# A change to a kernel

A Trainium2 kernel in Tile. Each change is traced through the code before it is run; then its result is given, and at the end why.

## The inputs

From the reference program:

~~~python
D_MODEL = 1024
BATCH = 1
SEQ = 1024
DEPTH = 1
HGRN_EXPAND = 128
HGRN_WIDTH = D_MODEL
HGRN_HEADS = HGRN_WIDTH // HGRN_EXPAND
HGRN_HEAD_V = HGRN_WIDTH // HGRN_HEADS
HGRN_CHUNK = 16
POOL_WINDOWS = (2, 4, 8, 16)
POOL_GROUPS = len(POOL_WINDOWS)
POOL_WIDTH = D_MODEL
POOL_GROUP_DIM = POOL_WIDTH // POOL_GROUPS
D_FF = 4 * D_MODEL
IN_COLS = 4 * HGRN_WIDTH + POOL_WIDTH + 2 * D_MODEL
DEEPNORM_ALPHA = (2.0 * DEPTH) ** 0.25
DEEPNORM_BETA = (8.0 * DEPTH) ** -0.25
LN_EPS = 1e-5
RMS_EPS = 1e-6
kernel_name = "hgrn2_multiscale_pool_gated_hybrid_deepnorm"
_drawn_inputs = setup_inputs
def setup_inputs(seed: int = 0) -> dict:
    key = jax.random.key(seed)
    ks = jax.random.split(key, 15)
    f32 = jnp.float32
    nrm = lambda k, s: jax.random.normal(k, s, f32)
    return {
        "x": nrm(ks[0], (BATCH, SEQ, D_MODEL)),
        "w_in": nrm(ks[1], (DEPTH, D_MODEL, IN_COLS)) * D_MODEL ** -0.5,
        "lb_logits": nrm(ks[2], (DEPTH + 1, HGRN_WIDTH)) * 0.5,
        "hgrn_norm_g": 1.0 + 0.05 * nrm(ks[3], (DEPTH, HGRN_WIDTH)),
        "w_a": nrm(ks[4], (DEPTH, HGRN_WIDTH, D_MODEL)) * HGRN_WIDTH ** -0.5,
        "w_pool": nrm(ks[5], (DEPTH, POOL_GROUPS, POOL_GROUP_DIM, POOL_GROUP_DIM)) * POOL_GROUP_DIM ** -0.5,
        "pool_scale": 1.0 + 0.05 * nrm(ks[6], (DEPTH, POOL_WIDTH)),
        "w_out": nrm(ks[7], (DEPTH, D_MODEL, D_MODEL)) * (D_MODEL ** -0.5) * DEEPNORM_BETA,
        "ln1_g": 1.0 + 0.05 * nrm(ks[8], (DEPTH, D_MODEL)),
        "ln1_b": 0.02 * nrm(ks[9], (DEPTH, D_MODEL)),
        "w_up": nrm(ks[10], (DEPTH, D_MODEL, D_FF)) * D_MODEL ** -0.5,
        "w_down": nrm(ks[11], (DEPTH, D_FF, D_MODEL)) * (D_FF ** -0.5) * DEEPNORM_BETA,
        "ln2_g": 1.0 + 0.05 * nrm(ks[12], (DEPTH, D_MODEL)),
        "ln2_b": 0.02 * nrm(ks[13], (DEPTH, D_MODEL)),
    }
def setup_inputs(seed=0):
    import zlib
    import numpy as np
    out = dict(_drawn_inputs(seed))
    spreads = {}
    factors = {'lb_logits': 6.24, 'hgrn_norm_g': 8.0, 'pool_scale': 4.593, 'ln1_b': 2.727, 'ln2_b': 2.755}
    for name, (base, spread) in spreads.items():
        noise = np.random.default_rng([zlib.crc32(name.encode()), seed]).standard_normal(out[name].shape)
        drawn = base * np.exp(spread * noise) if base else spread * noise
        out[name] = __import__('jax').numpy.asarray(drawn.astype(out[name].dtype))
    for name, factor in factors.items():
        out[name] = (out[name] * factor).astype(out[name].dtype)
    return out
~~~

## The kernel

This version passes the check below.

~~~python
import math
from contextlib import ExitStack, nullcontext
import concourse.bass as bass
import concourse.tile as tile
from concourse import mybir
from concourse.masks import make_identity
from concourse._compat import with_exitstack
F32 = mybir.dt.float32
F32R = mybir.dt.float32r
U32 = mybir.dt.uint32
AF = mybir.ActivationFunctionType
ALU = mybir.AluOpType
_TC = dict(schedule_with_timeline_sim=True)
P = 128
S = 1024
D = 1024
FF = 4096
KT = D // P
HEADS = 8
HALF = 512
CH = HALF // P
SUB = 16
NB = HALF // SUB
HALO = 16
WINDOWS = (2, 4, 8, 16)
ALPHA = 2.0 ** 0.25
LN_EPS = 1e-5
RMS_EPS = 1e-6
QSCALE = float(P) ** -0.5
PSUM = bass.MemoryType.PSUM
@with_exitstack
def tile_hybrid_block(
    ctx: ExitStack,
    tc: tile.TileContext,
    x: bass.AP,
    w_in: bass.AP,
    lb_logits: bass.AP,
    hgrn_norm_g: bass.AP,
    w_a: bass.AP,
    w_pool: bass.AP,
    pool_scale: bass.AP,
    w_out: bass.AP,
    ln1_g: bass.AP,
    ln1_b: bass.AP,
    w_up: bass.AP,
    w_down: bass.AP,
    ln2_g: bass.AP,
    ln2_b: bass.AP,
    out: bass.AP,
):
    nc = tc.nc
    V, A, G, PE = nc.vector, nc.scalar, nc.gpsimd, nc.tensor
    x2, out2 = x[0], out[0]
    w_in, w_a, w_out, w_up, w_down, w_pool = (
        t[0] for t in (w_in, w_a, w_out, w_up, w_down, w_pool)
    )
    const = ctx.enter_context(tc.tile_pool(name="const", bufs=1))
    act = ctx.enter_context(tc.tile_pool(name="act", bufs=42))
    wp = ctx.enter_context(tc.tile_pool(name="wp", bufs=3))
    rows = ctx.enter_context(tc.tile_pool(name="rows", bufs=8))
    pp = ctx.enter_context(tc.tile_pool(name="pp", bufs=4, space=PSUM))
    seq = [0]
    def nm(s):
        seq[0] += 1
        return f"{s}_{seq[0]}"
    def act_tile():
        return act.tile([P, HALF], F32R, tag="act", name=nm("act"))
    def ps_tile(tag="pj", bufs=4):
        return pp.tile([P, HALF], F32, tag=tag, name=nm("ps_" + tag), bufs=bufs)
    def f(t):
        return t.bitcast(F32)
    def load_weight(src, shape, pool=None, tag="", bufs=3, urgent=True):
        n = shape[0] * shape[1]
        pool = pool or wp
        with tc.high_priority() if urgent else nullcontext():
            raw = wp.tile([P, 1024], F32, tag="raw", name=nm("raw"), bufs=2)
            hi = pool.tile([P, 1024], F32R, tag=tag + "wh", name=nm("wh"), bufs=bufs)
            lo = pool.tile([P, 1024], F32R, tag=tag + "wl", name=nm("wl"), bufs=bufs)
            nc.sync.dma_start(out=raw[:, :n].rearrange("p (a b) -> p a b", b=shape[1]), in_=src)
            A.copy(hi[:, :n], raw[:, :n])
            V.tensor_sub(lo[:, :n], raw[:, :n], f(hi[:, :n]))
        return tuple(t[:, :n].rearrange("p (a b) -> p a b", b=shape[1]) for t in (hi, lo))
    def load_cols(src, c0, kt=KT, ncols=P, **kw):
        return load_weight(src[:, c0 : c0 + ncols].rearrange("(k p) c -> p k c", p=P), (kt, ncols), **kw)
    def load_rows(src, r0, **kw):
        return load_weight(src[r0 : r0 + P, :].rearrange("p (k c) -> p k c", c=HALF), (2, HALF), **kw)
    def mm3(ps, terms):
        n = len(terms)
        for i, (wh, wl, xh, xl) in enumerate(terms):
            PE.matmul(ps, wh, xh, start=i == 0, stop=False)
            PE.matmul(ps, wh, xl, start=False, stop=False)
            PE.matmul(ps, wl, xh, start=False, stop=i == n - 1)
    def split_act(src):
        hi, lo = act_tile(), act_tile()
        A.copy(hi, src)
        V.tensor_sub(lo, src, f(hi))
        return hi, lo
    ident = const.tile([P, P], F32, name="ident")
    make_identity(nc, ident)
    cmask = const.tile([P, P], F32, name="cmask")
    G.memset(cmask, 1.0)
    G.affine_select(
        out=cmask, in_=cmask, compare_op=ALU.is_ge, fill=0.0, base=0,
        pattern=[[1, P]], channel_multiplier=-1,
    )
    starts = const.tile([P, NB, SUB], F32, name="starts")
    G.memset(starts, 0.0)
    G.memset(starts[:, :, 0:1], 1.0)
    eps_rms = const.tile([P, 1], F32, name="eps_rms")
    G.memset(eps_rms, RMS_EPS)
    eps_ln = const.tile([P, 1], F32, name="eps_ln")
    G.memset(eps_ln, LN_EPS)
    inv_n = const.tile([P, HALO], F32, name="inv_n")
    for i in range(HALO):
        G.memset(inv_n[:, i : i + 1], 1.0 / (i + 1))
    att = [const.tile([P, CH, P], F32, name=f"att{i}") for i in range(2)]
    for t in att:
        G.memset(t, 0.0)
    xh = [[None] * KT for _ in range(2)]
    xl = [[None] * KT for _ in range(2)]
    def split_x(u, rt, th, tl, step=CH, banks=False):
        for k in range(KT):
            th[u][k], tl[u][k] = act_tile(), act_tile()
        for c0 in range(0, CH, step):
            w = slice(c0 * P, (c0 + step) * P)
            for k in range(KT):
                ps = ps_tile("hg" if k % 2 and banks else "tr", 2)
                for c in range(c0, c0 + step):
                    PE.transpose(ps[:, c * P : (c + 1) * P], rt[c][:, k * P : (k + 1) * P], ident)
                A.copy(th[u][k][:, w], ps[:, w])
                V.tensor_sub(tl[u][k][:, w], ps[:, w], f(th[u][k][:, w]))
    rt = []
    for t in range(8):
        rt.append(rows.tile([P, D], F32, tag="rows", name=nm("xr")))
        nc.sync.dma_start(out=rt[t], in_=x2[t * P : (t + 1) * P, :])
        if t == 0:
            early = {D: load_cols(w_in, D, urgent=False)}
    split_x(0, rt[:CH], xh, xl, 2, True)
    early[0] = load_cols(w_in, 0, urgent=False)
    split_x(1, rt[CH:], xh, xl, CH, True)
    prm_r = const.tile([32, P], F32, name="prm_r")
    nc.sync.dma_start(out=prm_r[0:16, :], in_=lb_logits.rearrange("l (j p) -> (l j) p", p=P))
    nc.sync.dma_start(out=prm_r[16:24, :], in_=hgrn_norm_g[0].rearrange("(j p) -> j p", p=P))
    nc.sync.dma_start(out=prm_r[24:32, :], in_=pool_scale[0].rearrange("(j p) -> j p", p=P))
    prm = const.tile([P, 32], F32, name="prm")
    ps = ps_tile("tr", 2)
    PE.transpose(ps[:, 0:32], prm_r, ident[0:32, 0:32])
    V.tensor_copy(prm, ps[:, 0:32])
    g_col, pscale = prm[:, 16:24], prm[:, 24:32]
    lb = const.tile([P, 8], F32, name="lb")
    one_lb = const.tile([P, 8], F32, name="one_lb")
    e01 = const.tile([P, 16], F32, name="e01")
    V.tensor_max(lb, prm[:, 0:8], prm[:, 8:16])
    V.tensor_sub(e01[:, 0:8], prm[:, 0:8], lb)
    V.tensor_sub(e01[:, 8:16], prm[:, 8:16], lb)
    A.activation(e01, e01, AF.Exp)
    V.tensor_add(lb, e01[:, 0:8], e01[:, 8:16])
    V.reciprocal(lb, lb)
    V.tensor_mul(lb, lb, e01[:, 0:8])
    V.tensor_scalar(one_lb, lb, -1.0, 1.0, ALU.mult, ALU.add)
    with tc.tile_pool(name="tmp", bufs=1) as tmp:
        def tt(tag, bufs=1):
            return tmp.tile([P, HALF], F32, tag=tag, name=nm(tag), bufs=bufs)
        def tw(tag, bufs=1):
            return tmp.tile([P, HALO + HALF], F32, tag=tag, name=nm(tag), bufs=bufs)
        def small(tag, shape, bufs=2):
            return tmp.tile(shape, F32, tag=tag, name=nm(tag), bufs=bufs)
        def project(c0, evac):
            wh, wl = early[c0] if c0 in early else load_cols(w_in, c0)
            for u in range(2):
                ps = ps_tile()
                n = HALF // 2 if c0 == D and u == 0 else HALF
                for w in (slice(i, i + n) for i in range(0, HALF, n)):
                    mm3(ps[:, w], [(wh[:, k], wl[:, k], xh[u][k][:, w], xl[u][k][:, w]) for k in range(KT)])
                with tc.high_priority():
                    evac(u, ps)
        def head_inputs(h):
            fs, qs, og = [], [], []
            def ev_f(u, ps):
                t = tw("sig", 4)[:, :HALF]
                A.activation(t, ps, AF.Sigmoid)
                V.tensor_scalar(t, t, one_lb[:, h : h + 1], lb[:, h : h + 1], ALU.mult, ALU.add)
                fs.append(t)
            def ev_q(u, ps):
                t = tt("q", 3)
                A.activation(t, ps, AF.Sigmoid)
                V.scalar_tensor_tensor(t, ps, QSCALE, t, ALU.mult, ALU.mult)
                qs.append(t)
            def ev_og(u, ps):
                t = tt("og", 3)
                A.activation(t, ps, AF.Sigmoid)
                og.append(t)
            project(1 * D + h * P, ev_f)
            project(0 * D + h * P, ev_q)
            project(3 * D + h * P, ev_og)
            return fs, qs, og
        def pair_values(h):
            ws = [
                load_weight(
                    w_in[k4 * P : (k4 + 4) * P, 2 * D + h * P : 2 * D + (h + 2) * P].rearrange("(k p) c -> p k c", p=P),
                    (4, 2 * P),
                )
                for k4 in (0, 4)
            ]
            vs = []
            for u in range(2):
                v = tmp.tile([P, CH, 2, P], F32, tag="v", name=nm("v"), bufs=3)
                vs.append(v)
                for c2 in range(0, CH, 2):
                    ps = ps_tile()
                    for c in range(2):
                        w = slice((c2 + c) * P, (c2 + c + 1) * P)
                        mm3(ps[:, c * 2 * P : (c + 1) * 2 * P], [
                            (xh[u][k][:, w], xl[u][k][:, w], *(wt[:, k % 4] for wt in ws[k // 4])) for k in range(KT)
                        ])
                    with tc.high_priority():
                        A.copy(v[:, c2 : c2 + 2].rearrange("p c h d -> p (c h d)"), ps)
            return vs
        def blk(t):
            return t.rearrange("p (b s) -> p b s", s=SUB)
        def pair(t):
            return t.rearrange("p (b e s) -> p b e s", e=2, s=SUB)
        def half64(t, e):
            return t.rearrange("p (c e b s) -> p c e b s", e=2, b=2, s=2 * SUB)[:, :, e]
        def bc(a, shape):
            return a.unsqueeze(len(a.shape)).to_broadcast(shape)
        def hgrn(h, u, ft, q, v, og, state):
            fd = tt("tA")
            V.tensor_tensor_scan(fd, starts.rearrange("p b s -> p (b s)"), ft, 1.0, ALU.max, ALU.mult)
            V.tensor_scalar(ft, ft, -1.0, 1.0, ALU.mult, ALU.add)
            k = ft
            r = tt("tC")
            V.reciprocal(r, fd)
            T = small("T", [P, NB])
            G.tensor_copy(T, blk(fd)[:, :, SUB - 1])
            T2 = T.rearrange("p (b e) -> p b e", e=2)
            p32 = small("p32", [P, CH, 4])
            p32f = p32.rearrange("p c b -> p (c b)")
            G.tensor_mul(p32f, T2[:, :, 0], T2[:, :, 1])
            p64 = small("p64", [P, CH, 2])
            p32p = p32f.rearrange("p (b e) -> p b e", e=2)
            G.tensor_mul(p64.rearrange("p c e -> p (c e)"), p32p[:, :, 0], p32p[:, :, 1])
            dec = small("dec", [P, CH])
            G.tensor_mul(dec, p64[:, :, 0], p64[:, :, 1])
            eq = small("eq", [P, CH, 4])
            G.memset(eq[:, :, 0:1], 1.0)
            G.tensor_copy(eq[:, :, 1], p32[:, :, 0])
            G.tensor_copy(eq[:, :, 2], p64[:, :, 0])
            G.tensor_mul(eq[:, :, 3], p64[:, :, 0], p32[:, :, 2])
            ek = small("ek", [P, CH, 4])
            G.memset(ek[:, :, 3:4], 1.0)
            G.tensor_copy(ek[:, :, 2], p32[:, :, 3])
            G.tensor_copy(ek[:, :, 1], p64[:, :, 1])
            G.tensor_mul(ek[:, :, 0], p64[:, :, 1], p32[:, :, 1])
            V.tensor_mul(q, q, fd)
            kc = tt("tD")
            V.tensor_mul(kc, k, r)
            kr = tt("tE")
            V.tensor_mul(blk(kr), blk(kc), bc(T, [P, NB, SUB]))
            V.tensor_copy(pair(kc)[:, :, 0], pair(kr)[:, :, 0])
            qc = tt("tF")
            V.tensor_copy(pair(qc)[:, :, 1], pair(q)[:, :, 1])
            V.tensor_mul(
                pair(qc)[:, :, 0], pair(q)[:, :, 0],
                bc(pair(r)[:, :, 0, SUB - 1], [P, NB // 2, SUB]),
            )
            V.tensor_mul(pair(q)[:, :, 1], pair(q)[:, :, 1], bc(T2[:, :, 0], [P, NB // 2, SUB]))
            V.tensor_mul(pair(kr)[:, :, 0], pair(kr)[:, :, 0], bc(T2[:, :, 1], [P, NB // 2, SUB]))
            q64 = tmp.tile([P, CH, 2, 32], F32, tag="q64", name=nm("q64"))
            k64 = tmp.tile([P, CH, 2, 32], F32, tag="k64", name=nm("k64"))
            V.tensor_copy(q64[:, :, 0], half64(q, 1)[:, :, 0])
            V.tensor_mul(q64[:, :, 1], half64(q, 1)[:, :, 1], bc(p32[:, :, 2], [P, CH, 32]))
            V.tensor_copy(k64[:, :, 1], half64(kr, 0)[:, :, 1])
            V.tensor_mul(k64[:, :, 0], half64(kr, 0)[:, :, 0], bc(p32[:, :, 1], [P, CH, 32]))
            qi = tt("tA")
            b32 = lambda t: t.rearrange("p (b s) -> p b s", s=32)
            V.tensor_mul(b32(qi), b32(q), bc(eq.rearrange("p c b -> p (c b)"), [P, 16, 32]))
            ke = tt("tC")
            V.tensor_mul(b32(ke), b32(kr), bc(ek.rearrange("p c b -> p (c b)"), [P, 16, 32]))
            pt = ps_tile("tr", 2)
            for c in range(CH):
                PE.transpose(pt[:, c * P : (c + 1) * P], ke[:, c * P : (c + 1) * P], ident)
            ket = tt("tH")
            A.copy(ket, pt)
            ds = ps_tile("hg", 2)
            for c in range(CH):
                PE.matmul(ds[:, c * P : (c + 1) * P], ket[:, c * P : (c + 1) * P], v[:, c, h % 2], start=True, stop=True)
            st = tt("st", 2)
            for c in range(CH):
                o = st[:, c * P : (c + 1) * P]
                if state is None and c == 0:
                    V.tensor_copy(o, ds[:, 0:P])
                else:
                    prev = state[:, 3 * P :] if c == 0 else st[:, (c - 1) * P : c * P]
                    V.scalar_tensor_tensor(o, prev, dec[:, c : c + 1], ds[:, c * P : (c + 1) * P], ALU.mult, ALU.add)
            sc = ps_tile("hg", 2)
            for c in range(CH):
                w = slice(c * P, (c + 1) * P)
                PE.matmul(sc[:, w], kc[:, w], qc[:, w], start=True, stop=True)
            for c in range(CH):
                PE.matmul(
                    sc[0:64, c * P + 64 : (c + 1) * P],
                    k64[:, c].rearrange("p a b -> p (a b)"),
                    q64[:, c].rearrange("p a b -> p (a b)"),
                    start=True, stop=True,
                )
            for c in range(CH):
                for b in (0, 2):
                    lo = c * P + b * 32
                    PE.matmul(
                        sc[b * 32 : b * 32 + 32, lo + 32 : lo + 64],
                        kr[:, lo : lo + 32], q[:, lo + 32 : lo + 64], start=True, stop=True,
                    )
            at = att[(2 * h + u) % 2]
            V.copy_predicated(
                at, cmask.bitcast(U32).unsqueeze(1).to_broadcast([P, CH, P]),
                sc.rearrange("p (c t) -> p c t", t=P),
            )
            o = ps_tile("hg", 2)
            for c in range(CH):
                w = slice(c * P, (c + 1) * P)
                first = state is None and c == 0
                PE.matmul(o[:, w], at[:, c], v[:, c, h % 2], start=True, stop=first)
                if not first:
                    prev = state[:, 3 * P :] if c == 0 else st[:, (c - 1) * P : c * P]
                    PE.matmul(o[:, w], qi[:, w], prev, start=False, stop=True)
            ss = small("ss", [P, CH])
            on = tt("tH")
            for c in range(CH):
                w = slice(c * P, (c + 1) * P)
                A.activation(on[:, w], o[:, w], AF.Square, accum_out=ss[:, c : c + 1])
            A.activation(ss, ss, AF.Sqrt, bias=eps_rms, scale=1.0 / P)
            V.reciprocal(ss, ss)
            for c in range(CH):
                w = slice(c * P, (c + 1) * P)
                A.activation(on[:, w], o[:, w], AF.Copy, scale=ss[:, c : c + 1])
            pt = ps_tile("tr", 2)
            for c in range(CH):
                PE.transpose(pt[:, c * P : (c + 1) * P], on[:, c * P : (c + 1) * P], ident)
            V.scalar_tensor_tensor(og, pt, g_col[:, h : h + 1], og, ALU.mult, ALU.mult)
            return st, split_act(og)
        m = [None] * 8
        def apply_w_a(hp, parts):
            ws = [load_rows(w_a, (hp + i) * P) for i in range(2)]
            for j in range(8):
                if m[j] is None:
                    m[j] = rows.tile([P, S], F32, tag="rows", name=nm("m"))
            for u in range(2):
                for j in range(8):
                    ps = ps_tile()
                    mm3(ps, [
                        (*(w[:, j // CH, j % CH * P : (j % CH + 1) * P] for w in ws[i]), *parts[hp + i][u])
                        for i in range(2)
                    ])
                    mu = m[j][:, u * HALF : (u + 1) * HALF]
                    if hp == 0:
                        A.copy(mu, ps)
                    else:
                        V.tensor_add(mu, mu, ps)
        nxt = head_inputs(0)
        vs_nxt = pair_values(0)
        parts = {}
        for h in range(HEADS):
            fs, qs, og = nxt
            if h % 2 == 0:
                vs = vs_nxt
            state, parts[h] = None, []
            for u in range(2):
                state, hl = hgrn(h, u, fs[u], qs[u], vs[u], og[u], state)
                parts[h].append(hl)
            if h + 1 < HEADS:
                nxt = head_inputs(h + 1)
                if h % 2:
                    vs_nxt = pair_values(h + 1)
            if h >= 2 and h % 2 == 0:
                apply_w_a(h - 2, parts)
        def pool_inputs(g):
            pv = [[None, None], [None, None]]
            for i in range(2):
                def ev_pv(u, ps):
                    t = tw("sig", 4)
                    if u == 0:
                        G.memset(t[:, 0:HALO], 0.0)
                    else:
                        G.tensor_copy(t[:, 0:HALO], pv[i][0][:, HALF:])
                    A.copy(t[:, HALO:], ps)
                    pv[i][u] = t
                project(4 * D + (2 * g + i) * P, ev_pv)
            return pv
        pv = pool_inputs(0)
        apply_w_a(6, parts)
        merged = [[None] * KT for _ in range(2)]
        for g, win in enumerate(WINDOWS):
            if g:
                pv = pool_inputs(g)
            pl = [[None, None], [None, None]]
            for u in range(2):
                for i in range(2):
                    cur = pv[i][u]
                    for lev in range(g + 1):
                        s = 1 << lev
                        nx = tw("tA" if lev % 2 == 0 else "tC")
                        lo = 2 * s - 1
                        V.tensor_add(nx[:, lo:], cur[:, lo:], cur[:, lo - s : HALO + HALF - s])
                        cur = nx
                    pd = tt("tD")
                    V.scalar_tensor_tensor(pd, cur[:, HALO:], 1.0 / win, pv[i][u][:, HALO:], ALU.mult, ALU.subtract)
                    if u == 0:
                        V.tensor_mul(pd[:, : win - 1], cur[:, HALO : HALO + win - 1], inv_n[:, : win - 1])
                        V.tensor_sub(pd[:, : win - 1], pd[:, : win - 1], pv[i][u][:, HALO : HALO + win - 1])
                    hl = tmp.tile([P, 2, HALF], F32R, tag="v", name=nm("pl"), bufs=3)
                    hi, lo = hl[:, 0], hl[:, 1]
                    A.copy(hi, pd)
                    V.tensor_sub(lo, pd, f(hi))
                    pl[u][i] = (hi, lo)
            wph, wpl = load_cols(w_pool[g], 0, kt=2, ncols=256)
            for i in range(2):
                j = 2 * g + i
                gb = [None, None]
                def ev_gb(u, ps):
                    gb[u] = tt("og", 3)
                    A.activation(gb[u], ps, AF.Sigmoid)
                def ev_ga(u, ps):
                    t = tt("tE")
                    A.activation(t, ps, AF.Sigmoid)
                    mu = m[j][:, u * HALF : (u + 1) * HALF]
                    V.tensor_mul(mu, mu, t)
                project(6 * D + j * P, ev_gb)
                project(5 * D + j * P, ev_ga)
                for u in range(2):
                    ps = ps_tile()
                    mm3(ps, [
                        (wph[:, c, i * P : (i + 1) * P], wpl[:, c, i * P : (i + 1) * P], *pl[u][c])
                        for c in range(2)
                    ])
                    V.scalar_tensor_tensor(gb[u], ps, pscale[:, j : j + 1], gb[u], ALU.mult, ALU.mult)
                    mu = m[j][:, u * HALF : (u + 1) * HALF]
                    V.tensor_add(mu, mu, gb[u])
                    merged[u][j] = split_act(mu)
    with tc.tile_pool(name="mlp", bufs=1) as mp:
        lng = {}
        for name, src in (("g1", ln1_g), ("b1", ln1_b), ("g2", ln2_g), ("b2", ln2_b)):
            lng[name] = mp.tile([P, D], F32, tag="ln_" + name[0], name="ln_" + name)
            nc.scalar.dma_start(out=lng[name], in_=src.to_broadcast([P, D]))
        def stats(t, cc, st):
            V.bn_stats(st[:, cc], t[:, cc * HALF : (cc + 1) * HALF])
        def layer_norm(t, st, gk, bk, fast=False):
            mv = mp.tile([P, 4], F32, tag="lmv", name=nm("lmv"), bufs=4)
            mean, rstd = mv[:, 0:1], mv[:, 2:3]
            V.bn_aggr(mv[:, 0:2], st)
            A.activation(rstd, mv[:, 1:2], AF.Sqrt, bias=eps_ln)
            halves = [slice(i * HALF, (i + 1) * HALF) for i in range(2)]
            if fast:
                for w in halves:
                    V.scalar_tensor_tensor(t[:, w], t[:, w], mean, lng[gk][:, w], ALU.subtract, ALU.mult)
                V.reciprocal(rstd, rstd)
                for w in halves:
                    V.scalar_tensor_tensor(t[:, w], t[:, w], rstd, lng[bk][:, w], ALU.mult, ALU.add)
                return
            V.reciprocal(rstd, rstd)
            V.tensor_scalar(mv[:, 3:4], mean, rstd, -1.0, ALU.mult, ALU.mult)
            A.activation(t, t, AF.Identity, bias=mv[:, 3:4], scale=rstd)
            V.tensor_mul(t, t, lng[gk])
            G.tensor_add(t, t, lng[bk])
        def stat_tile():
            return mp.tile([P, 2, 6], F32, tag="lst", name=nm("lst"), bufs=8)
        moving = dict(pool=mp, tag="m", bufs=4)
        r = [None] * 8
        st1 = [None] * 8
        x1h = [[None] * KT for _ in range(2)]
        x1l = [[None] * KT for _ in range(2)]
        for cc in range(2):
            wo = []
            for k2 in range(0, KT, 2):
                hi, lo = load_weight(
                    w_out[k2 * P : (k2 + 2) * P, cc * HALF : (cc + 1) * HALF].rearrange("(k p) c -> p k c", p=P),
                    (2, HALF), **({} if cc == 0 and k2 < 6 else moving),
                )
                for k in range(2):
                    wo.append((hi[:, k], lo[:, k]))
            for t in range(8):
                u, c = divmod(t, CH)
                if cc == 0:
                    r[t] = rows.tile([P, D], F32, tag="rows", name=nm("r"))
                    st1[t] = stat_tile()
                    nc.sync.dma_start(out=r[t], in_=x2[t * P : (t + 1) * P, :])
                ps = ps_tile()
                w = slice(c * P, (c + 1) * P)
                mm3(ps, [(merged[u][k][0][:, w], merged[u][k][1][:, w], *wo[k]) for k in range(KT)])
                rc = r[t][:, cc * HALF : (cc + 1) * HALF]
                V.scalar_tensor_tensor(rc, rc, ALPHA, ps, ALU.mult, ALU.add)
                stats(r[t], cc, st1[t])
                if cc == 1:
                    layer_norm(r[t], st1[t], "g1", "b1", c >= CH - 2)
                    if c == CH - 1:
                        split_x(u, r[u * CH : t + 1], x1h, x1l)
        def up(ws, u):
            hs = []
            for wh, wl in ws:
                ps = ps_tile()
                mm3(ps, [(wh[:, k], wl[:, k], x1h[u][k], x1l[u][k]) for k in range(KT)])
                with tc.high_priority():
                    rl = mp.tile([P, HALF], F32, tag="rl", name=nm("rl"), bufs=3)
                    A.activation(rl, ps, AF.Relu)
                    V.tensor_mul(rl, rl, rl)
                    hs.append(split_act(rl))
            return hs
        def down(hs, wd, u, first, last):
            for c in range(CH):
                t = u * CH + c
                w = slice(c * P, (c + 1) * P)
                st = stat_tile() if last else None
                for cc in range(2):
                    ps = ps_tile("hg" if cc else "pj", 2 if cc else 4)
                    mm3(ps, [
                        (hh[:, w], hl[:, w], wh[:, cc], wl[:, cc])
                        for (hh, hl), (wh, wl) in zip(hs, wd)
                    ])
                    y = r[t][:, cc * HALF : (cc + 1) * HALF]
                    if first:
                        V.scalar_tensor_tensor(y, y, ALPHA, ps, ALU.mult, ALU.add)
                    else:
                        V.tensor_add(y, y, ps)
                    if last:
                        stats(r[t], cc, st)
                if last:
                    layer_norm(r[t], st, "g2", "b2", t == 7)
                    for i, q in enumerate((nc.sync, nc.scalar) if t == 7 else (nc.sync,)):
                        w = slice(i * HALF, (i + 1) * HALF if t == 7 else D)
                        q.dma_start(out=out2[t * P : (t + 1) * P, w], in_=r[t][:, w])
        NF = 2
        blocks = [range(i, i + NF) for i in range(0, FF // P, NF)]
        for fb in blocks[:-2]:
            ws = [load_cols(w_up, i * P) for i in fb]
            hs = [up(ws, u) for u in range(2)]
            wd = [load_rows(w_down, i * P, **moving) for i in fb]
            for u in range(2):
                down(hs[u], wd, u, fb[0] == 0, False)
        ws = [load_cols(w_up, i * P) for i in blocks[-2]]
        hs = [up(ws, u) for u in range(2)]
        ws = [load_cols(w_up, i * P) for i in blocks[-1]]
        wd = [
            load_rows(w_down, i * P, **moving)
            for b in blocks[-2:] for i in b
        ]
        for u in range(2):
            hs[u] += up(ws, u)
            down(hs[u], wd, u, False, True)
_INS = [
    "x", "w_in", "lb_logits", "hgrn_norm_g", "w_a", "w_pool", "pool_scale", "w_out",
    "ln1_g", "ln1_b", "w_up", "w_down", "ln2_g", "ln2_b",
]
_OUTS = [((1, 1024, 1024), "float32")]
def kernel(**inputs):
    import numpy as _np
    import concourse.bacc as _bacc
    import concourse.tile as _tile
    from concourse import mybir as _mybir
    from concourse.bass_utils import run_bass_kernel_spmd as _run
    nc = _bacc.Bacc("TRN2", target_bir_lowering=False, num_devices=1)
    arrays, args = {}, []
    for name in _INS:
        a = _np.ascontiguousarray(inputs[name])
        arrays[f"in_{name}_dram"] = a
        args.append(nc.dram_tensor(f"in_{name}_dram", a.shape, _mybir.dt.from_np(a.dtype), kind="ExternalInput").ap())
    for i, (shape, dtype) in enumerate(_OUTS):
        dt = _mybir.dt.from_np(_np.dtype(dtype))
        args.append(nc.dram_tensor(f"out_{i}_dram", shape, dt, kind="ExternalOutput").ap())
    with _tile.TileContext(nc, **_TC) as tc:
        tile_hybrid_block(tc, *args)
    r = _run(nc, [arrays], core_ids=[0])
    got = tuple(r.results[0][f"out_{i}_dram"] for i in range(len(_OUTS)))
    return got[0]
~~~

## The check

Each version is built for the chip and then run in the instruction-level simulator with its race detector on. The run must end, and the outputs must be finite and agree with the reference within bounds. A version can fail by a data race, a semaphore race, a deadlock, NaN or inf, wrong values, a read of memory that it has not written, or a refusal by the build. The simulator fills memory that was never written with NaN and refuses most reads of bytes that still belong to an earlier tile. Tile gives a tile its slot at its first write; tiles of one tag take their slots in the order in which the code first writes them, while other ready work may be reordered; a deadlock over slots is found when the kernel is built. The race detector takes semaphore waits and drains, with what follows from them, as order. Queue order serves between TensorE's matmuls and transposes, except in the row-tile case below; on another engine it does not order a compute instruction's write after an earlier compute instruction's read, whatever the distance. It also counts as data races, when nothing orders them, two engines on one PSUM bank and 32-partition quadrant, reads included; two matmuls from different row tiles of one tiling mode into one bank and quadrant; and two Pool instructions in which different Q7 cores both read or both write the same 16 partitions, the cores being counted from each operand's start partition. A wait on an engine's compute instruction covers its earlier compute instructions. Most reads of SBUF or PSUM bytes last written under another tensor's name are refused, padding included.

## Change 1, to the kernel above

~~~diff
--- before.py
+++ after.py
@@ -55,10 +55,14 @@
         t[0] for t in (w_in, w_a, w_out, w_up, w_down, w_pool)
     )
     const = ctx.enter_context(tc.tile_pool(name="const", bufs=1))
-    act = ctx.enter_context(tc.tile_pool(name="act", bufs=42))
-    wp = ctx.enter_context(tc.tile_pool(name="wp", bufs=3))
     rows = ctx.enter_context(tc.tile_pool(name="rows", bufs=8))
     pp = ctx.enter_context(tc.tile_pool(name="pp", bufs=4, space=PSUM))
+    hd = ctx.enter_context(tc.tile_pool(name="hd", bufs=1, space=bass.MemoryType.DRAM))
+    stat = ctx.enter_context(tc.tile_pool(name="stat", bufs=1))
+    act_scope = ExitStack()
+    act = act_scope.enter_context(tc.tile_pool(name="act", bufs=42))
+    w_scope = ExitStack()
+    wp = w_scope.enter_context(tc.tile_pool(name="wp", bufs=3, side="right"))
     seq = [0]
     def nm(s):
         seq[0] += 1
@@ -103,9 +107,6 @@
         out=cmask, in_=cmask, compare_op=ALU.is_ge, fill=0.0, base=0,
         pattern=[[1, P]], channel_multiplier=-1,
     )
-    starts = const.tile([P, NB, SUB], F32, name="starts")
-    G.memset(starts, 0.0)
-    G.memset(starts[:, :, 0:1], 1.0)
     eps_rms = const.tile([P, 1], F32, name="eps_rms")
     G.memset(eps_rms, RMS_EPS)
     eps_ln = const.tile([P, 1], F32, name="eps_ln")
@@ -113,9 +114,6 @@
     inv_n = const.tile([P, HALO], F32, name="inv_n")
     for i in range(HALO):
         G.memset(inv_n[:, i : i + 1], 1.0 / (i + 1))
-    att = [const.tile([P, CH, P], F32, name=f"att{i}") for i in range(2)]
-    for t in att:
-        G.memset(t, 0.0)
     xh = [[None] * KT for _ in range(2)]
     xl = [[None] * KT for _ in range(2)]
     def split_x(u, rt, th, tl, step=CH, banks=False):
@@ -158,7 +156,13 @@
     V.reciprocal(lb, lb)
     V.tensor_mul(lb, lb, e01[:, 0:8])
     V.tensor_scalar(one_lb, lb, -1.0, 1.0, ALU.mult, ALU.add)
-    with tc.tile_pool(name="tmp", bufs=1) as tmp:
+    with tc.tile_pool(name="tmp", bufs=1, side="right") as tmp:
+        starts = tmp.tile([P, NB, SUB], F32, name="starts")
+        G.memset(starts, 0.0)
+        G.memset(starts[:, :, 0:1], 1.0)
+        att = [tmp.tile([P, CH, P], F32, name=f"att{i}") for i in range(2)]
+        for t in att:
+            G.memset(t, 0.0)
         def tt(tag, bufs=1):
             return tmp.tile([P, HALF], F32, tag=tag, name=nm(tag), bufs=bufs)
         def tw(tag, bufs=1):
@@ -437,38 +441,60 @@
                     mu = m[j][:, u * HALF : (u + 1) * HALF]
                     V.tensor_add(mu, mu, gb[u])
                     merged[u][j] = split_act(mu)
-    with tc.tile_pool(name="mlp", bufs=1) as mp:
-        lng = {}
-        for name, src in (("g1", ln1_g), ("b1", ln1_b), ("g2", ln2_g), ("b2", ln2_b)):
-            lng[name] = mp.tile([P, D], F32, tag="ln_" + name[0], name="ln_" + name)
-            nc.scalar.dma_start(out=lng[name], in_=src.to_broadcast([P, D]))
-        def stats(t, cc, st):
-            V.bn_stats(st[:, cc], t[:, cc * HALF : (cc + 1) * HALF])
-        def layer_norm(t, st, gk, bk, fast=False):
-            mv = mp.tile([P, 4], F32, tag="lmv", name=nm("lmv"), bufs=4)
-            mean, rstd = mv[:, 0:1], mv[:, 2:3]
-            V.bn_aggr(mv[:, 0:2], st)
-            A.activation(rstd, mv[:, 1:2], AF.Sqrt, bias=eps_ln)
-            halves = [slice(i * HALF, (i + 1) * HALF) for i in range(2)]
-            if fast:
-                for w in halves:
-                    V.scalar_tensor_tensor(t[:, w], t[:, w], mean, lng[gk][:, w], ALU.subtract, ALU.mult)
-                V.reciprocal(rstd, rstd)
-                for w in halves:
-                    V.scalar_tensor_tensor(t[:, w], t[:, w], rstd, lng[bk][:, w], ALU.mult, ALU.add)
-                return
+    def stats(t, cc, st):
+        V.bn_stats(st[:, cc], t[:, cc * HALF : (cc + 1) * HALF])
+    def layer_norm(t, st, gamma, beta, fast=False):
+        mv = stat.tile([P, 4], F32, tag="lmv", name=nm("lmv"), bufs=4)
+        mean, rstd = mv[:, 0:1], mv[:, 2:3]
+        V.bn_aggr(mv[:, 0:2], st)
+        A.activation(rstd, mv[:, 1:2], AF.Sqrt, bias=eps_ln)
+        halves = [slice(i * HALF, (i + 1) * HALF) for i in range(2)]
+        if fast:
+            for w in halves:
+                V.scalar_tensor_tensor(t[:, w], t[:, w], mean, gamma[:, w], ALU.subtract, ALU.mult)
             V.reciprocal(rstd, rstd)
-            V.tensor_scalar(mv[:, 3:4], mean, rstd, -1.0, ALU.mult, ALU.mult)
-            A.activation(t, t, AF.Identity, bias=mv[:, 3:4], scale=rstd)
-            V.tensor_mul(t, t, lng[gk])
-            G.tensor_add(t, t, lng[bk])
-        def stat_tile():
-            return mp.tile([P, 2, 6], F32, tag="lst", name=nm("lst"), bufs=8)
+            for w in halves:
+                V.scalar_tensor_tensor(t[:, w], t[:, w], rstd, beta[:, w], ALU.mult, ALU.add)
+            return
+        V.reciprocal(rstd, rstd)
+        V.tensor_scalar(mv[:, 3:4], mean, rstd, -1.0, ALU.mult, ALU.mult)
+        A.activation(t, t, AF.Identity, bias=mv[:, 3:4], scale=rstd)
+        V.tensor_mul(t, t, gamma)
+        G.tensor_add(t, t, beta)
+    def stat_tile():
+        return stat.tile([P, 2, 6], F32, tag="lst", name=nm("lst"), bufs=8)
+    def ln_params(pool, **srcs):
+        out = []
+        for name, src in srcs.items():
+            out.append(pool.tile([P, D], F32, tag="ln_" + name, name="ln_" + name))
+            nc.scalar.dma_start(out=out[-1], in_=src.to_broadcast([P, D]))
+        return out
+    NP = FF // P // 2
+    hid = [[hd.tile([P, HALF], F32, tag=f"h{i}_{s}", name=f"h{i}_{s}") for s in range(7)] for i in range(NP)]
+    r = [None] * 8
+    xc = {name: [None] * CH for name in ("a11", "a12", "a22", "s1", "s2", "s3", "s4")}
+    xf = {name: [None] * CH for name in ("a11", "a12")}
+    def split(src, tile_of):
+        hi, lo = tile_of(), tile_of()
+        A.copy(hi, src)
+        V.tensor_sub(lo, src, f(hi))
+        return hi, lo
+    def transposed(u, k):
+        ps = ps_tile("tr", 2)
+        for c in range(CH):
+            PE.transpose(ps[:, c * P : (c + 1) * P], r[u * CH + c][:, k * P : (k + 1) * P], ident)
+        return ps
+    def first_tokens():
+        for k in range(KT):
+            name, kp = ("a11", "a12")[k // CH], k % CH
+            ps = transposed(0, k)
+            xc[name][kp] = split(ps, act_tile)
+            xf[name][kp] = f(act_tile())
+            A.copy(xf[name][kp], ps)
+    with tc.tile_pool(name="wo", bufs=1, side="right", reuse_waits="tile") as mp:
+        g1, b1 = ln_params(mp, g1=ln1_g, b1=ln1_b)
         moving = dict(pool=mp, tag="m", bufs=4)
-        r = [None] * 8
         st1 = [None] * 8
-        x1h = [[None] * KT for _ in range(2)]
-        x1l = [[None] * KT for _ in range(2)]
         for cc in range(2):
             wo = []
             for k2 in range(0, KT, 2):
@@ -491,61 +517,183 @@
                 V.scalar_tensor_tensor(rc, rc, ALPHA, ps, ALU.mult, ALU.add)
                 stats(r[t], cc, st1[t])
                 if cc == 1:
-                    layer_norm(r[t], st1[t], "g1", "b1", c >= CH - 2)
-                    if c == CH - 1:
-                        split_x(u, r[u * CH : t + 1], x1h, x1l)
-        def up(ws, u):
-            hs = []
-            for wh, wl in ws:
-                ps = ps_tile()
-                mm3(ps, [(wh[:, k], wl[:, k], x1h[u][k], x1l[u][k]) for k in range(KT)])
-                with tc.high_priority():
-                    rl = mp.tile([P, HALF], F32, tag="rl", name=nm("rl"), bufs=3)
-                    A.activation(rl, ps, AF.Relu)
-                    V.tensor_mul(rl, rl, rl)
-                    hs.append(split_act(rl))
-            return hs
-        def down(hs, wd, u, first, last):
-            for c in range(CH):
-                t = u * CH + c
-                w = slice(c * P, (c + 1) * P)
-                st = stat_tile() if last else None
-                for cc in range(2):
-                    ps = ps_tile("hg" if cc else "pj", 2 if cc else 4)
-                    mm3(ps, [
-                        (hh[:, w], hl[:, w], wh[:, cc], wl[:, cc])
-                        for (hh, hl), (wh, wl) in zip(hs, wd)
-                    ])
-                    y = r[t][:, cc * HALF : (cc + 1) * HALF]
-                    if first:
-                        V.scalar_tensor_tensor(y, y, ALPHA, ps, ALU.mult, ALU.add)
-                    else:
-                        V.tensor_add(y, y, ps)
-                    if last:
-                        stats(r[t], cc, st)
-                if last:
-                    layer_norm(r[t], st, "g2", "b2", t == 7)
-                    for i, q in enumerate((nc.sync, nc.scalar) if t == 7 else (nc.sync,)):
-                        w = slice(i * HALF, (i + 1) * HALF if t == 7 else D)
-                        q.dma_start(out=out2[t * P : (t + 1) * P, w], in_=r[t][:, w])
-        NF = 2
-        blocks = [range(i, i + NF) for i in range(0, FF // P, NF)]
-        for fb in blocks[:-2]:
-            ws = [load_cols(w_up, i * P) for i in fb]
-            hs = [up(ws, u) for u in range(2)]
-            wd = [load_rows(w_down, i * P, **moving) for i in fb]
-            for u in range(2):
-                down(hs[u], wd, u, fb[0] == 0, False)
-        ws = [load_cols(w_up, i * P) for i in blocks[-2]]
-        hs = [up(ws, u) for u in range(2)]
-        ws = [load_cols(w_up, i * P) for i in blocks[-1]]
-        wd = [
-            load_rows(w_down, i * P, **moving)
-            for b in blocks[-2:] for i in b
-        ]
-        for u in range(2):
-            hs[u] += up(ws, u)
-            down(hs[u], wd, u, False, True)
+                    layer_norm(r[t], st1[t], g1, b1, c >= CH - 2)
+                    if t == CH - 1:
+                        first_tokens()
+    w_scope.close()
+    with tc.tile_pool(name="up", bufs=1, side="right", reuse_waits="tile") as up:
+        def c_tile():
+            return up.tile([P, HALF], F32, tag="c", name=nm("c"), bufs=8)
+        def x_tile():
+            return up.tile([P, HALF], F32R, tag="x", name=nm("x"), bufs=14)
+        def second_tokens():
+            s1 = []
+            for kp in range(CH):
+                ps = transposed(1, kp)
+                a21 = c_tile()
+                A.copy(a21, ps)
+                ps = transposed(1, kp + CH)
+                xc["a22"][kp] = split(ps, x_tile if kp < 3 else act_tile)
+                s1.append(f(act_tile()))
+                V.tensor_add(s1[kp], a21, ps)
+                V.tensor_sub(a21, xf["a11"][kp], a21)
+                xc["s3"][kp] = split(a21, x_tile)
+                s2 = xf["a11"][kp]
+                V.tensor_sub(s2, s1[kp], s2)
+                xc["s2"][kp] = split(s2, act_tile)
+                V.tensor_sub(xf["a12"][kp], xf["a12"][kp], s2)
+            for kp in range(CH):
+                xc["s1"][kp] = split(s1[kp], act_tile)
+            for kp in range(CH):
+                xc["s4"][kp] = split(xf["a12"][kp], act_tile)
+        def w_raw(i):
+            raw = []
+            for kh in range(2):
+                t = up.tile([P, CH, 2, P], F32, tag="raw", name=nm("raw"), bufs=2)
+                nc.sync.dma_start(
+                    out=t.rearrange("p k n c -> p k (n c)"),
+                    in_=w_up[kh * HALF : (kh + 1) * HALF, i * 2 * P : (i + 1) * 2 * P].rearrange("(k p) c -> p k c", p=P),
+                )
+                raw += [t[:, :, 0], t[:, :, 1]]
+            return raw
+        def w_part(src):
+            return split(src, lambda: up.tile([P, CH, P], F32R, tag="w", name=nm("w"), bufs=14))
+        def w_diff(a, b):
+            t = up.tile([P, CH, P], F32, tag="t", name=nm("t"), bufs=3)
+            V.tensor_sub(t, a, b)
+            return t
+        def prod(ps, w, name, first):
+            wh, wl = w
+            for k, (th, tl) in enumerate(xc[name]):
+                PE.matmul(ps, wh[:, k], th, start=first and k == 0, stop=False, skip_group_check=True)
+                PE.matmul(ps, wh[:, k], tl, start=False, stop=False, skip_group_check=True)
+                PE.matmul(ps, wl[:, k], th, start=False, stop=k == CH - 1, skip_group_check=True)
+        def copied(ps):
+            t = c_tile()
+            A.copy(t, ps)
+            return t
+        def added(a, ps):
+            V.tensor_add(a, a, ps)
+            return a
+        def relu2(t, src):
+            A.activation(t, src, AF.Relu)
+            A.activation(t, t, AF.Square)
+            return t
+        for i in range(NP):
+            b11, b12, b21, b22 = w_raw(i)
+            pa, pc, pz = ps_tile(), ps_tile(), ps_tile("hg", 2)
+            prod(pa, w_part(b11), "a11", True)
+            c11 = copied(pa)
+            prod(pc, w_part(b21), "a12", True)
+            if i == 0:
+                second_tokens()
+            t1 = w_diff(b12, b11)
+            t2 = w_diff(b22, t1)
+            prod(pa, w_part(t2), "s2", False)
+            h11 = relu2(added(c11, pc), c11)
+            c21 = copied(pa)
+            prod(pz, w_part(w_diff(b22, b12)), "s3", True)
+            c22 = copied(pz)
+            prod(pa, w_part(t1), "s1", False)
+            V.tensor_sub(t2, b21, t2)
+            prod(pz, w_part(t2), "a22", False)
+            h22 = relu2(added(c22, pa), c22)
+            prod(pa, w_part(b22), "s4", False)
+            h21 = relu2(added(c21, pz), c21)
+            h12 = relu2(c_tile(), pa)
+            def put(slot, t):
+                nc.sync.dma_start(out=hid[i][slot], in_=t)
+            s1 = c_tile()
+            V.tensor_add(s1, h21, h22)
+            put(4, s1)
+            put(3, h22)
+            V.tensor_sub(h21, h11, h21)
+            put(5, h21)
+            put(0, h11)
+            s2 = c_tile()
+            V.tensor_sub(s2, s1, h11)
+            put(2, s2)
+            s4 = c_tile()
+            V.tensor_sub(s4, h12, s2)
+            put(1, h12)
+            put(6, s4)
+    act_scope.close()
+    M = 4
+    with tc.tile_pool(name="dn", bufs=1, reuse_waits="tile") as dn:
+        g2, b2 = ln_params(dn, g2=ln2_g, b2=ln2_b)
+        def d_tile(tag, bufs, dt=F32):
+            return dn.tile([P, 2, HALF], dt, tag=tag, name=nm(tag), bufs=bufs)
+        def d_split(src, tag):
+            return split(src, lambda: d_tile(tag, 8, F32R))
+        def d_diff(a, b):
+            t = d_tile("dt", 4)
+            V.tensor_sub(t, a, b)
+            return t
+        touched = set()
+        def add_to(t, n, ps):
+            y = r[t][:, n * HALF : (n + 1) * HALF]
+            if (t, n) not in touched:
+                V.scalar_tensor_tensor(y, y, ALPHA, ps, ALU.mult, ALU.add)
+                touched.add((t, n))
+            else:
+                V.tensor_add(y, y, ps)
+        steps = (
+            ("p1", 0, 1, True, (0, 0)), ("p2", 1, 0, True, (0, 0)), ("p6", 2, 1, False, (1, 0)),
+            ("p7", 5, 0, True, (1, 1)), ("p5", 4, 1, False, (1, 1)), ("p4", 3, 0, False, (1, 0)),
+            ("p3", 6, 1, False, (0, 1)),
+        )
+        NBLK = NP // M
+        for b in range(NBLK):
+            banks = [
+                [ps_tile() for _ in range(CH)],
+                [ps_tile(tag, 2) for tag in ("hg", "hg", "tr", "tr")],
+            ]
+            if b % 2:
+                banks.reverse()
+            ws = []
+            for g in range(2):
+                raw = dn.tile([P, 4, D], F32, tag="draw", name=nm("draw"), bufs=3)
+                r0 = (b * M + g * 2) * 2 * P
+                nc.sync.dma_start(out=raw, in_=w_down[r0 : r0 + 4 * P, :].rearrange("(k p) c -> p k c", p=P))
+                v = raw.rearrange("p (g s) (n c) -> p g s n c", s=2, n=2)
+                ws.append([v[:, :, s, n] for s in range(2) for n in range(2)])
+            t1, t2 = [None] * 2, [None] * 2
+            for name, slot, chain, fresh, (u, nh) in steps:
+                ops = []
+                for g in range(2):
+                    hf = d_tile("hf", 3)
+                    for p in range(2):
+                        nc.sync.dma_start(out=hf[:, p], in_=hid[b * M + g * 2 + p][slot])
+                    hp = d_split(hf, "dh")
+                    b11, b12, b21, b22 = ws[g]
+                    if name == "p6":
+                        t1[g] = d_diff(b12, b11)
+                        t2[g] = d_diff(b22, t1[g])
+                    elif name == "p4":
+                        V.tensor_sub(t2[g], b21, t2[g])
+                    src = dict(p1=b11, p2=b21, p6=t2[g], p5=t1[g], p4=t2[g], p3=b22).get(name)
+                    if name == "p7":
+                        src = d_diff(b22, b12)
+                    ops.append((*hp, *d_split(src, "dw")))
+                last = b == NBLK - 1
+                for c in range(CH):
+                    ps = banks[1 - chain][c]
+                    w = slice(c * P, (c + 1) * P)
+                    for n in range(M):
+                        hh, hl, wh, wl = (t[:, n % 2] for t in ops[n // 2])
+                        PE.matmul(ps, hh[:, w], wh, start=fresh and n == 0, stop=False, skip_group_check=True)
+                        PE.matmul(ps, hh[:, w], wl, start=False, stop=False, skip_group_check=True)
+                        PE.matmul(ps, hl[:, w], wh, start=False, stop=n == M - 1, skip_group_check=True)
+                    t = u * CH + c
+                    add_to(t, nh, ps)
+                    if last and name in ("p4", "p3"):
+                        st = stat_tile()
+                        for cc in range(2):
+                            stats(r[t], cc, st)
+                        layer_norm(r[t], st, g2, b2, t == CH - 1)
+                        for q, eng in enumerate((nc.sync, nc.scalar) if t == CH - 1 else (nc.sync,)):
+                            w = slice(q * HALF, (q + 1) * HALF if t == CH - 1 else D)
+                            eng.dma_start(out=out2[t * P : (t + 1) * P, w], in_=r[t][:, w])
 _INS = [
     "x", "w_in", "lb_logits", "hgrn_norm_g", "w_a", "w_pool", "pool_scale", "w_out",
     "ln1_g", "ln1_b", "w_up", "w_down", "ln2_g", "ln2_b",
~~~

### Trace

**Step 1. Hunks in order.**
- Pools: `act` (42) and `wp` move into their own `ExitStack`s, `wp` on the right side. New are `hd` (DRAM) and `stat`.
- `starts` and the two `att` tiles move from `const` to `tmp`, which is now on the right.
- `layer_norm` takes tiles as arguments, and its small tiles come from `stat`. `ln_params` loads gamma and beta.
- `hid` adds 16×7 DRAM tiles. `xc` and `xf` hold activation parts. `first_tokens` writes `act` tiles through PSUM tag `tr`.
- Pool `wo` replaces part of `mlp`, then `w_scope.close()`.
- Pool `up` has tags c (8), x (14), raw (2), w (14), t (3). A seven-product scheme runs on `pj` and `hg`, with stores to `hid`.
- `act_scope.close()`, then pool `dn` with draw (3), hf (3), dh (8), dw (8), dt (4), and all eight PSUM banks.

**Step 2. Space while `tmp` is open, in bytes.**
- `const`: 512+512+32+32+64+512+128+32+32+64 = 1920.
- `rows` 32768, `stat` 128+512 = 640, `act` 42·2048 = 86016, `wp` 8·4096 = 32768.
- `tmp`: starts and att 6144, sig 4·2112 = 8448, q and og 12288, v 12288, tA and tC 4224, tD/tE/tF/tH 8192, st 4096, q64 and k64 2048, small tags 832. That is 58560.
- Total: 212672 against 208 KiB = 212992. It fits, by a narrow margin. The Trainium skill's SBUF page gives the 208 only as approximate, so a little doubt stays here.

**Step 3. Space in the later phases.** `wo` stands on 154112 and adds 8192+32768, giving 195072. `up` stands on 35328+86016 and adds 16384+28672+8192+28672+6144 = 88064, giving 209408. `dn` stands on 35328 and adds 8192+49152+12288+32768+32768+16384 = 151552, giving 186880. All are below the limit.

**Step 4. Pool nesting.** On the right, `wp` opens, `tmp` opens and closes, `wo` opens and closes, `w_scope` closes, then `up` opens and closes. On the left, `act` is the last opened and closes before `dn` opens. The order is last in, first out on both sides.

**Step 5. Are `starts` and `att` written before use?** `G.memset(starts, 0.0)` and the loop over `att` stand at the head of the `tmp` block, before `hgrn`. The masked-out part of `att` is therefore zero, and the predicated copy never sets it. No fault.

**Step 6. `act` slots in `first_tokens`.** It runs at `t == CH - 1` with `cc == 1`, after the matmuls of t = 0..3 have read `merged[0]`. `merged[1]` holds 16 tiles. Each of the 8 trips takes hi, lo and a full copy, so 24 are added. The peak is 40 of 42.

**Step 7. `act` slots in `second_tokens`, first loop.** After `merged[1]` is released, 24 are live: a11 8, a12 8, `xf` a11 4, `xf` a12 4.
- Trip kp=0: a22 goes to `x_tile`, s1 adds 1 (25), the s2 split adds 2 (27). `V.tensor_sub(xf["a12"][kp], xf["a12"][kp], s2)` is the last reader of `xf` a11[0], leaving 26.
- kp=1 ends at 28 and kp=2 at 30.
- kp=3: a22 uses `act_tile`, 32; s1, 33; s2 split, 35; release, 34.

Tag x receives 3·2 for a22 and 4·2 for s3, exactly 14 of 14, and the sources are not in that tag, so x fits.

**Step 8. Second loop.** `xc["s1"][kp] = split(s1[kp], act_tile)` adds 2 and frees 1 each trip: 34→36→35→37→36→38→37→39→38. It fits.

**Step 9. Third loop: does the last split fit?** `xc["s4"][kp] = split(xf["a12"][kp], act_tile)` starts at 38, which is a11 8, a12 8, s1 8, s2 8, a22[3] 2 and `xf` a12 4.
- kp=0: 40, then 39. kp=1: 41, then 40. kp=2: 42, then 41.
- kp=3: `A.copy(hi, src)` takes slot 42. `V.tensor_sub(lo, src, f(hi))` makes the first write of lo, which needs a 43rd slot, while `src` is `xf["a12"][3]` and still occupies one.

Can another tile go first? All tiles under `xc` are read again by `prod` at i=1 and up to i=15. The `w` tiles of later products are first written in code order, and those products need s4 at i=0 through `prod(pa, w_part(b22), "s4", False)`. The source's slot opens only after the subtraction, and the subtraction waits for a slot. Nothing breaks this cycle. The steady set, 5·8+2 = 42, fills the tag exactly and leaves no room for the source.

**Step 10. Could the count be off by a freed copy?** The four `xf` a11 tiles were counted as released and so was every s1 source. `f(...)` is a bitcast of the same tile and adds no slot. All `merged` tiles were taken as gone. This is the most favourable count, and it still gives 43.

**Step 11. PSUM and arithmetic in `up`.** `pa` and `pc` use `pj`, `pz` uses `hg`. Successive reads of `pa` (`copied(pa)`, `added(c22, pa)`) lie between accumulating matmuls, and the PSUM page allows a synchronised read of a partial sum. The second group without `start` in `pa` adds onto set bits, as wanted. In weights, t1 = b12−b11, t2 = b22−t1, then b21−t2. These match the seven-product form, with `hid` slots 0..6 each written once. c needs at most h11, h21, h22, h12, s1, s2, s4 = 7 of 8.

**Step 12. `dn`, tag dt (4).** At step p6 both g trips make `t1[g]` and `t2[g]`: four tiles. At p7, `src = d_diff(b22, b12)` needs a fifth. `t1` is still to be read by p5 and `t2` by p4, both later in `steps`. Could p5's split of t1 run ahead? It writes `dw` tiles, whose first writes come in code order after p7's, and p7's need the fifth dt tile. That is a second cycle over slots, independent of step 9.

**Step 13. Remaining places.** `dn` chains: p1, p6, p5, p3 run in one bank set; p2 starts the other, and p7 restarts it, then p4. `banks.reverse()` only swaps tags. DRAM reads of `hid` follow writes through the same tile names, so Tile orders them. No data race emerges.

**Step 14. Weighing.** The narrow margin of step 2 is a slight risk of a space refusal. Two slot cycles are certain on every schedule: `act` at the last s4 split (43 against 42), and `dt` at p7 (5 against 4). The first is met first, when the kernel is built. The forecast is a deadlock over tile slots.

Verdict before the run: it deadlocks (chance of passing: 4 in 100).

### Result

The version deadlocked.

~~~text
DeadlockException: Deadlock detected!
Tile act_1255_7836 (needed by I-7838, InstTensorTensor from kernel.py::480) is waiting for a slot of tag 'act' of pool 'act' (bufs=42); all of that tag's slots are held by act_1151_7422, act_1152_7423, act_1155_7433, act_1156_7434, act_1159_7444, act_1160_7445, act_1163_7455, act_1164_7456, act_1167_7466, act_1168_7467, act_1171_7477, act_1172_7478, act_1175_7488, act_1176_7489, act_1179_7499, act_1180_7500, act_1181_7503, act_1208_7715, act_1209_7716, act_1218_7744, act_1219_7745, act_1228_7773, act_1229_7774, act_1233_7790, act_1234_7791, act_1238_7802, act_1239_7803, act_1240_7807, act_1241 [cut]
Tile ps_pj_1307_8119 (needed by I-8143, InstMatmult from kernel.py::568) is waiting for a slot of tag 'pj' of pool 'pp' (bufs=4); all of that tag's slots are held by ps_pj_1192_7654, ps_pj_1277_7960, ps_pj_1278_7961, ps_pj_1306_8118.
Tile raw_1334_8274 (needed by I-8275, InstDMACopy from kernel.py::553) is waiting for a slot of tag 'raw' of pool 'up' (bufs=2); all of that tag's slots are held by raw_1305_8116, raw_1333_8272.
Tile w_1320_8182 (needed by I-8184, InstTensorCopy from kernel.py::479) is waiting for a slot of tag 'w' of pool 'up' (bufs=14); all of that tag's slots are held by w_1269_7920, w_1270_7921, w_1287_8001, w_1288_8002, w_1294_8042, w_1295_8043, w_1296_8059, w_1297_8060, w_1298_8078, w_1299_8079, w_1312_8139, w_1313_8140, w_1316_8159, w_1317_8160.
Tile t_1343_8313 (needed by I-8314, InstTensorTensor from kernel.py::563) is waiting for a slot of tag 't' of pool 'up' (bufs=3); all of that tag's slots are held by t_1314_8155, t_1315_8157, t_1319_8180.
If the tiles on a line above must be live at the same time, raise bufs= for their tag or give some of them another tag.
  line 717, in kernel: with _tile.TileContext(nc, **_TC) as tc:
~~~

## Trying a fix

Step 9 holds: act_1255_7836 is the 43rd tile of `act` (bufs=42), wanted by the subtraction at kernel.py::480. The s4 sources need slots outside `act`; `a21` is idle by then. Step 12's fifth `dt` tile needs bufs=5.

~~~diff
--- before.py
+++ after.py
@@ -528,5 +528,5 @@
             return up.tile([P, HALF], F32R, tag="x", name=nm("x"), bufs=14)
         def second_tokens():
-            s1 = []
+            s1, s4 = [], []
             for kp in range(CH):
                 ps = transposed(1, kp)
@@ -542,9 +542,10 @@
                 V.tensor_sub(s2, s1[kp], s2)
                 xc["s2"][kp] = split(s2, act_tile)
-                V.tensor_sub(xf["a12"][kp], xf["a12"][kp], s2)
+                V.tensor_sub(a21, xf["a12"][kp], s2)
+                s4.append(a21)
             for kp in range(CH):
                 xc["s1"][kp] = split(s1[kp], act_tile)
             for kp in range(CH):
-                xc["s4"][kp] = split(xf["a12"][kp], act_tile)
+                xc["s4"][kp] = split(s4[kp], act_tile)
         def w_raw(i):
             raw = []
@@ -627,5 +628,5 @@
             return split(src, lambda: d_tile(tag, 8, F32R))
         def d_diff(a, b):
-            t = d_tile("dt", 4)
+            t = d_tile("dt", 5)
             V.tensor_sub(t, a, b)
             return t
~~~

The `xf` a12 tiles now leave `act` in the first loop: the s4 loop starts at 34 and ends at exactly 42. Tag c holds c11 and four `a21` tiles, 5 of 8. At p7 the fifth `dt` slot serves g=0 and then g=1, and `dn` grows by 4096 to 190976 bytes. The remaining risk is a race or numerical fault that the deadlock hid. Chance of passing: 82 in 100.

The patched version passed the check.

The pass confirms that 42 `act` slots and eight `c` slots suffice, and that five `dt` slots are enough. No run held `dt` at 4 with `act` cured, so that hunk is not proven needed; the patched version was not run on a chip. The patch cures the fault and keeps the whole change. It gives up 4096 bytes in `dn` and some slack in tag `c`. A 15th slot in tag `x` for the last `lo` would serve too.

## Why change 1 failed

The rule comes from the check's text and the message: a tile takes its slot at its first write, so a write that reads a tile of its own full tag cannot wait for that tile's release. Before the change no split into tag `act` read from tag `act`: the sources were PSUM tiles, `m` rows, `og` or `rl`, in other tags or pools, so a source never competed with its own `hi` and `lo`.

On a chip. The build stops while the instructions are being ordered, so no program exists and nothing reaches a chip.

The trace in hindsight. Step 9 decided it, and steps 6 to 8, which lead up to it, recount to the same figures.

The pass of the patched version settles the space doubt of step 2, since it keeps the same `tmp` phase. Step 12's count of five `dt` tiles against four follows from the code, but the message does not list it, and the patched version mends both places at once.

To carry over. When a change fills a tag with long-lived hi/lo splits, count the slots at the first write of the last `lo`, with the source and `hi` still live; a steady set that exactly fills the tag leaves no slot for a source in that tag.
